# A change to a kernel

A Trainium2 kernel in Tile. Each change is traced through the code before it is run; then its result is given, and at the end why.

## The inputs

From the reference program:

~~~python
D_MODEL = 1024
BATCH = 1
SEQ = 256
DEPTH = 2
GRID_W = 64
CTX_LEN = 256
CHUNK = 64
N_MIXERS = 2
RET_HEADS = 4
RET_QK = D_MODEL
RET_V = 2 * D_MODEL
RET_DK = RET_QK // RET_HEADS
RET_DV = RET_V // RET_HEADS
RET_IN = 2 * RET_QK + 2 * RET_V
GLA_HEADS = 4
GLA_K = D_MODEL // 2
GLA_V = D_MODEL
GLA_DK = GLA_K // GLA_HEADS
GLA_DV = GLA_V // GLA_HEADS
GLA_GATE_RANK = 16
GLA_TAU = 16.0
GLA_IN = 2 * GLA_K + 2 * GLA_V + 2 * GLA_GATE_RANK
D_FF = ((8 * D_MODEL // 3 + 255) // 256) * 256
N_EXPERTS = 8
TOP_K = 2
D_FF_EXPERT = 7 * D_MODEL // 2
ROPE_BASE = 10000.0
EPS = 1e-6
N_RET = (DEPTH + 1) // 2
N_GLA = DEPTH // 2
kernel_name = 'hybrid_retention_gla_moe_prefix_dit'
_drawn_inputs = setup_inputs
def setup_inputs(seed: int = 0) -> dict:
    key = jax.random.key(seed)
    keys = iter(jax.random.split(key, 32))
    f32 = jnp.float32
    d = D_MODEL
    def nrm(shape, scale):
        return jax.random.normal(next(keys), shape, f32) * scale
    base_decay = jnp.log(-jnp.log1p(-(2.0 ** (-5.0 - jnp.arange(RET_HEADS, dtype=f32)))))
    return {
        'x': nrm((BATCH, SEQ, d), 1.0),
        'c': nrm((BATCH, d), 1.0),
        'ctx': nrm((BATCH, CTX_LEN, d), 1.0),
        'c_ctx': nrm((d,), 1.0),
        'ada_w': nrm((DEPTH, d, 6 * d), 0.5 * d ** -0.5),
        'ada_b': nrm((DEPTH, 6 * d), 0.02),
        'norm_mix_g': 1.0 + nrm((DEPTH, d), 0.02),
        'norm_ffn_g': 1.0 + nrm((DEPTH, d), 0.02),
        'final_g': 1.0 + nrm((d,), 0.02),
        'ret_w_in': nrm((N_RET, d, RET_IN), d ** -0.5),
        'ret_log_decay': base_decay[None, None, :] + nrm((N_RET, 2, RET_HEADS), 0.1),
        'ret_gn_w': 1.0 + nrm((N_RET, RET_V), 0.02),
        'ret_gn_b': nrm((N_RET, RET_V), 0.02),
        'ret_w_out': nrm((N_RET, RET_V, d), RET_V ** -0.5),
        'gla_w_in': nrm((N_GLA, d, GLA_IN), d ** -0.5),
        'gla_w_gate_up': nrm((N_GLA, 2, GLA_GATE_RANK, GLA_K), GLA_GATE_RANK ** -0.5),
        'gla_b_gate': nrm((N_GLA, 2, GLA_K), 0.1),
        'gla_norm_g': 1.0 + nrm((N_GLA, GLA_V), 0.02),
        'gla_w_out': nrm((N_GLA, GLA_V, d), GLA_V ** -0.5),
        'ffn_w_gate': nrm((N_RET, d, D_FF), d ** -0.5),
        'ffn_w_up': nrm((N_RET, d, D_FF), d ** -0.5),
        'ffn_w_down': nrm((N_RET, D_FF, d), D_FF ** -0.5),
        'moe_w_router': nrm((N_GLA, d, N_EXPERTS), d ** -0.5),
        'moe_w_gate': nrm((N_GLA, N_EXPERTS, d, D_FF_EXPERT), d ** -0.5),
        'moe_w_up': nrm((N_GLA, N_EXPERTS, d, D_FF_EXPERT), d ** -0.5),
        'moe_w_down': nrm((N_GLA, N_EXPERTS, D_FF_EXPERT, d), D_FF_EXPERT ** -0.5),
    }
def setup_inputs(seed=0):
    import zlib
    import numpy as np
    out = dict(_drawn_inputs(seed))
    spreads = {}
    factors = {'norm_mix_g': 3.826,
     'norm_ffn_g': 4.301,
     'final_g': 3.003,
     'ret_gn_w': 8.0,
     'ret_gn_b': 8.0,
     'gla_b_gate': 5.438,
     'gla_norm_g': 8.0}
    for name, (base, spread) in spreads.items():
        noise = np.random.default_rng([zlib.crc32(name.encode()), seed]).standard_normal(out[name].shape)
        drawn = base * np.exp(spread * noise) if base else spread * noise
        out[name] = jnp.asarray(drawn.astype(out[name].dtype))
    for name, factor in factors.items():
        out[name] = (out[name] * factor).astype(out[name].dtype)
    return out
~~~

## The kernel

This version passes the check below. Parts that the changes do not touch are left out, as marked.

~~~python
from contextlib import ExitStack
from itertools import chain, cycle
import concourse.bass as bass
import concourse.tile as tile
from concourse import mybir
from concourse._compat import with_exitstack
F32 = mybir.dt.float32
F32R = mybir.dt.float32r
AF = mybir.ActivationFunctionType
OP = mybir.AluOpType
P = 128
D = 1024
KT = D // P
NTOK = 512
DFF = 2816
EPS = 1e-6
BUFS = {"raw": 4, "wlo": 3, "whi": 3}
STREAMS = ((0, slice(256, 512)), (1, slice(0, 256)))
@with_exitstack
def tile_hybrid(ctx: ExitStack, tc: tile.TileContext, a, out):
    nc = tc.nc
    cp = ctx.enter_context(tc.tile_pool(name="cp", bufs=1))
    wp = ctx.enter_context(tc.tile_pool(name="wp", bufs=3))
    state = {"pieces": 2}
    def held(ends=None):
        order = ExitStack()
        for ins in state.get("hold", ()) if ends is None else ends:
            order.enter_context(tc.issue_after(ins))
        return order
    def slot(kind, dt=F32R):
# ... lines 31 to 40 left out
    def wraw(src, cuts=None):
        k = src.shape[1]
        v = slot("raw", F32)[:, :k * src.shape[2]].rearrange("p (k n) -> p k n", k=k)
        with held(state.get("queue", ())):
            for ns in cuts or (slice(0, src.shape[2]),):
                i = nc.sync.dma_start(v[:, :, ns], src[:, :, ns])
        if "queue" in state:
            state["queue"] = [i.ins]
        return v
    def wsplit(src, lo_engine=nc.vector, cuts=None):
        if state.get("ready"):
            return state["ready"].pop(0)
        raw = wraw(src, cuts)
        k, n = src.shape[1:]
        hi, lo = (slot(kind)[:, :k * n].rearrange("p (k n) -> p k n", k=k) for kind in ("whi", "wlo"))
        with held():
            step = k // state["pieces"]
            for ns in cuts or (slice(0, n),):
                for ks in (slice(i, i + step) for i in range(0, k, step)):
                    state["split"] = nc.scalar.copy(hi[:, ks, ns], raw[:, ks, ns])
                    lo_engine.tensor_tensor(lo[:, ks, ns], raw[:, ks, ns], hi[:, ks, ns].bitcast(F32), OP.subtract)
        return hi, lo
    def rows(w, r0, nr, c0, ncol):
        return w[r0:r0 + nr, c0:c0 + ncol].rearrange("(k p) n -> p k n", p=P)
    def mm3(ps, lh, ll, rh, rl, first, last):
        nc.tensor.matmul(ps, lh, rh, start=first, stop=False)
        nc.tensor.matmul(ps, lh, rl, start=False, stop=False)
        nc.tensor.matmul(ps, ll, rh, start=False, stop=last)
    tp = ctx.enter_context(tc.tile_pool(name="tp", bufs=3))
# ... lines 70 to 76 stand in the diff
    nc.vector.memset(vec, 0.0)
    nc.sync.dma_start(vec[0:8, :], a["c"].rearrange("o (r p) -> (o r) p", p=P))
    nc.scalar.dma_start(vec[8:16, :], a["c_ctx"].rearrange("(r p) -> r p", p=P))
    nc.sync.dma_start(base, a["k_base"])
    nc.sync.dma_start(tokens[0], a["ctx"][0].rearrange("(t p) n -> p t n", p=P))
    nc.sync.dma_start(tokens[1], a["x"][0].rearrange("(t p) n -> p t n", p=P))
    nc.scalar.dma_start(adab, a["ada_b"].rearrange("l (r p) -> (l r) p", p=P))
# ... lines 84 to 88 left out
    ld = cp.tile([P, 2, 4], F32, name="ld")
    nc.scalar.dma_start(ld, a["ret_log_decay"][0].unsqueeze(0).to_broadcast([P, 2, 4]))
    ident = base[:, 0:128]
    sel2 = base[:, 128:130]
    ones = cp.tile([P, P], F32, name="ones")
    nc.vector.memset(ones, 1.0)
    inv = cp.tile([P, 1], F32, name="inv")
    nc.vector.memset(inv, 1.0 / D)
    epsc = cp.tile([P, 1], F32, name="epsc")
    nc.vector.memset(epsc, EPS)
# ... lines 99 to 101 left out
    hh = ap.tile([P, KT, NTOK], F32R, name="hh")
    hl = ap.tile([P, KT, NTOK], F32R, tag="hl", name="hl")
    vecT = cp.tile([P, 128], F32, name="vecT")
    wrt = cp.tile([P, KT, 8], F32, name="wrt")
    adabT = cp.tile([P, 96], F32, name="adabT")
    cT = cp.tile([P, KT, 32], F32, name="cT")
    nc.vector.memset(cT, 0.0)
    mods = [cp.tile([P, 48, 2], F32, name=f"mod{i}") for i in range(2)]
    def new_ps(name="ps", bufs=None, tag="ps"):
        return state["pp"].tile([P, 512], F32, tag=tag, name=name, bufs=bufs or state["banks"])
    def gain(layer, which, base_col, A=None, ks=slice(0, KT)):
        A = A or cp.tile([P, KT, 2], F32, name=f"A{layer}{which}")
        n = ks.stop - ks.start
        g = vecT[:, base_col + ks.start:base_col + ks.stop].unsqueeze(2).to_broadcast([P, n, 2])
        sc = mods[layer][:, which * 24 + 8 + ks.start:which * 24 + 8 + ks.stop, :]
        nc.vector.scalar_tensor_tensor(A[:, ks, :], sc, 1.0, g, OP.add, OP.mult)
        return A
    def ada_raw(layer, c, hf):
        return wraw(rows(a["ada_w"][layer], hf * 512, 512, c * 512, 512))
    def ada_cols(layer, c0, n):
        ada_flush()
        ps = new_ps("psada")
        raw = wraw(rows(a["ada_w"][layer], 0, D, c0, n))
# ... lines 125 to 128 left out
    def ada_chunk(layer, c):
        ada_flush()
        ps = new_ps("psada")
# ... lines 132 to 137 left out
    def ada_end(layer, c0, n, ps):
        parts = []
        for i in range(0, n, 256):
            parts.append(tp.tile([P, 256], F32, tag="acc", name="part", bufs=2))
            nc.scalar.copy(parts[-1], ps[:, i:i + 256])
        def finish():
            ps2 = new_ps("psada2")
            r, k = c0 // 128, n // 128
            for m in range(k):
                nc.tensor.matmul(ps2[:, 2 * m:2 * m + 2], parts[m // 2][:, m % 2 * 128:m % 2 * 128 + 128], sel2, start=True, stop=True)
            b = adabT[:, layer * 48 + r:layer * 48 + r + k].unsqueeze(2).to_broadcast([P, k, 2])
            nc.vector.tensor_tensor(mods[layer][:, r:r + k, :],
                                    ps2[:, 0:2 * k].rearrange("p (m s) -> p m s", s=2), b, OP.add)
        state["ada"] = finish
    def ada_flush():
        if state.get("ada"):
            state.pop("ada")()
    class Norm:
        def __init__(self, layer, which, A, stream):
            self.layer, self.which, self.A, (self.s, self.sl) = layer, which, A, stream
        def square(self, kt):
            if kt == 0:
                self.acc = tp.tile([P, 256], F32, tag="acc", name="acc", bufs=2)
            sq = self.acc if kt == 0 else tp.tile([P, 256], F32, tag="half", name="sq")
            nc.scalar.activation(sq, xs[self.s][:, kt, :], AF.Square)
            if kt == KT - 1:
                self.sq = sq
# ... lines 165 to 175 stand in the diff
            nc.vector.tensor_scalar(m, mean, scale, EPS, OP.mult, OP.add)
            self.ends = [nc.scalar.activation(t, m, AF.Sqrt).ins]
            nc.vector.reciprocal(r, t)
            nc.vector.tensor_tensor(u, m, r, OP.mult)
            nc.vector.tensor_tensor(u, u, r, OP.mult)
            nc.vector.tensor_scalar(u, u, -0.5, 1.5, OP.mult, OP.add)
            nc.vector.tensor_tensor(r, r, u, OP.mult)
            dg = tp.tile([P, 256], F32, tag="half", name="dg")
            for i in range(2):
                i = nc.vector.tensor_scalar(dg[:, i * 128:i * 128 + 128], ident, r[:, i:i + 1], None, OP.mult)
            self.ends.append(i.ins)
            self.dg = dg
        def spread(self):
            ps = new_ps("psr")[:, 0:256]
            nc.tensor.matmul(ps, ones, self.dg, start=True, stop=True)
            self.r = tp.tile([P, 256], F32, tag="rstd", name="rstd", bufs=2)
            nc.scalar.copy(self.r, ps)
        def apply(self, *kts):
            s, sl = self.s, self.sl
            A = self.A() if callable(self.A) else self.A
            for kt in kts:
                tmp = tp.tile([P, 256], F32, tag="half", name="tmp")
                B = mods[self.layer][:, self.which * 24 + kt, s:s + 1]
                nc.vector.scalar_tensor_tensor(tmp, xs[s][:, kt, :], A[:, kt, s:s + 1], self.r, OP.mult, OP.mult)
                nc.scalar.activation(hh[:, kt, sl], tmp, AF.Identity, bias=B)
                nc.vector.scalar_tensor_tensor(hl[:, kt, sl], tmp, B, hh[:, kt, sl].bitcast(F32), OP.add, OP.subtract)
        def all(self):
            for kt in range(KT):
                self.square(kt)
# ... lines 205 to 207 left out
    class Boundary:
        def __init__(self, layer, which, base_col, order):
            A = []
            def get():
                if not A:
                    A.append(gain(layer, which, base_col))
                return A[0]
            self.order = order
            self.first, self.second = (Norm(layer, which, get, st) for st in order)
        def before(self, part, mt):
            if part == 0:
                self.first.square(mt)
            else:
                self.second.square(mt)
                if mt == 0:
                    self.first.stat()
                if mt == 2:
                    self.first.spread()
                if mt >= 3:
                    self.first.apply(mt - 3)
                if mt == KT - 1:
# ... lines 229 to 237 left out
    def add_gated(mt, ps, layer, which, streams, off=0):
        for s, sl in streams:
            g = mods[layer][:, which * 24 + 16 + mt, s:s + 1]
            i = nc.vector.scalar_tensor_tensor(xs[s][:, mt, :], ps[:, sl.start - off:sl.stop - off], g, xs[s][:, mt, :],
                                               OP.mult, OP.add)
            state["added"] = i.ins
    with ExitStack() as ph:
# ... lines 245 to 247 left out
        ps = new_ps("psv")
        nc.tensor.transpose(ps[:, :16], vec[0:16, :], ident[:16, :16])
# ... lines 250 to 252 left out
        for st, t in zip(STREAMS[::-1], tokens):
            ss = tp.tile([P, 2], F32, tag="ss", name="ss", bufs=2)
            for i in range(2):
                nc.scalar.activation(junk, t[:, i, :], AF.Square, accum_out=ss[:, i:i + 1])
            norms.append(Norm(0, 0, None, st))
            norms[-1].root(ss, 1.0 / D)
        for kt in range(KT):
            ps = new_ps("psx")
            for tt in range(4):
                src = tokens[tt // 2]
                nc.tensor.transpose(ps[:, tt * 128:(tt + 1) * 128], src[:, tt % 2, kt * 128:(kt + 1) * 128], ident)
            nc.scalar.copy(xs[1][:, kt, :], ps[:, 0:256])
            nc.vector.tensor_copy(xs[0][:, kt, :], ps[:, 256:512])
        lat, cx = STREAMS
        def vectors():
            ps = new_ps("psv2")
            nc.tensor.transpose(ps[:, 128:224], adab, ident[:96, :96])
# ... lines 270 to 272 left out
        A = cp.tile([P, KT, 2], F32, name="A00")
# ... lines 274 to 295 left out
    for _ in steps:
# ... lines 297 to 307 left out
def retention(tc, nc, a, env, new_ps, wsplit, wraw, rows, mm3, add_gated, ada_chunk):
    hh, hl, vecT, ident, cp, tp, epsc = (env[k] for k in ("hh", "hl", "vecT", "ident", "cp", "tp", "epsc"))
    w_in = a["ret_w_in"][0]
    w_out = a["ret_w_out"][0]
    with ExitStack() as ph:
        rp = ph.enter_context(tc.tile_pool(name="rp", bufs=1, reuse_waits="tile"))
# ... lines 314 to 319 left out
            e = [tp.tile([P, NTOK], F32, tag="sq", bufs=2, name=f"e{i}")[:, :384] for i in range(2)]
# ... lines 321 to 326 left out
            e = [tp.tile([P, NTOK], F32, tag="sq", bufs=2, name=f"x{i}")[:, :384] for i in range(2)]
# ... lines 328 to 340 left out
        def qk_proj(h):
            res = []
            for which, c0 in (("q", h * 256), ("k", 3072 + h * 256)):
                wh, wl = wsplit(rows(w_in, 0, D, c0, 256))
                th, tl = pair([2, NTOK], which)
                for dt in range(2):
# ... lines 347 to 351 left out
                    t = tp.tile([P, NTOK], F32, tag="sq", bufs=2, name="t")
                    t, sw = (t[:, i:i + 256].rearrange("p (r c) -> p r c", r=4) for i in (0, 256))
                    src = ps[:, 256:512].rearrange("p (r c) -> p r c", r=4)
# ... lines 355 to 374 left out
                    t = tp.tile([P, NTOK], F32, tag="sq", bufs=2, name="t")[:, 0:qs.stop - qs.start]
# ... lines 376 to 400 left out
        def pv(pc, pl, v):
            o = [rp.tile([P, 4, 256], F32, tag="o", name="o", bufs=2) for _ in range(2)]
            for tt in range(4):
                ps = new_ps()
                src = [[t[:, jt, tt * 128:tt * 128 + 128] for t in pc] + [jt] for jt in range(2)]
# ... lines 406 to 437 left out
        def gated(h, o, g):
            oh, ol = [], []
            for ft in range(4):
# ... lines 441 to 444 left out
                u = tp.tile([P, NTOK], F32, tag="sq", bufs=2, name="u")
# ... lines 446 to 448 left out
                oh.append(rp.tile([P, NTOK], F32R, tag="g", name="oh", bufs=4))
# ... lines 450 to 455 left out
        def out_proj(h, oh, ol):
            ws = [wsplit(rows(w_out, h * 512, 512, nh * 512, 512)) for nh in range(2)]
            parts = [STREAMS] if h < 3 else [STREAMS[1:], STREAMS[:1]]
            for n, part in enumerate(parts):
                cols = slice(min(sl.start for _, sl in part), max(sl.stop for _, sl in part))
# ... lines 461 to 479 left out
        for _ in steps:
# ... lines 481 to 511 left out
def ffn(tc, nc, a, env, new_ps, wsplit, rows, mm3, add_gated):
    ada_chunk = env["ada_chunk"]
    hh, hl, tp = (env[k] for k in ("hh", "hl", "tp"))
    wg, wu, wd = (a["ffn_w_" + n][0] for n in ("gate", "up", "down"))
    with ExitStack() as ph:
        fp = ph.enter_context(tc.tile_pool(name="fp", bufs=2, reuse_waits="tile"))
        nc.sync.dma_start(env["wrt"], a["moe_w_router"][0].rearrange("(k p) e -> p k e", p=P))
        def up(c):
            ws = [wsplit(rows(w, 0, D, c * 256, 256)) for w in (wg, wu)]
            ah = fp.tile([P, 2, NTOK], F32R, tag="ah", name="ah")
            al = fp.tile([P, 2, NTOK], F32R, tag="al", name="al")
            banks = [[new_ps(), new_ps()] for _ in range(2)]
            for part, cols in enumerate([slice(0, 256), slice(256, 512)] if c == 0 else [slice(0, 512)]):
                ts = [tp.tile([P, NTOK], F32, tag="sq", bufs=2, name="t")[:, cols] for _ in range(2)]
# ... lines 526 to 541 left out
        def down(cs, acts):
            ws = [wsplit(rows(wd, c * 256, 256, 0, D)) for c in cs]
            last = len(cs) > 1
            for n, part in enumerate([[st] for st in env["edge2"].order] if last else [STREAMS]):
                cols = slice(min(sl.start for _, sl in part), max(sl.stop for _, sl in part))
                for mt in range(KT):
# ... lines 548 to 550 left out
                    for ft in range(k):
                        wh, wl = ws[ft // 2]
                        ah, al = acts[ft // 2]
# ... lines 554 to 570 left out
def gla(tc, nc, a, env, new_ps, wsplit, rows, mm3, add_gated):
    hh, hl, tp, vecT, ident, epsc = (env[k] for k in ("hh", "hl", "tp", "vecT", "ident", "epsc"))
# ... lines 573 to 575 left out
    with ExitStack() as ph:
        gp = ph.enter_context(tc.tile_pool(name="gp", bufs=1, reuse_waits="tile"))
# ... lines 578 to 583 left out
        one = gp.tile([P, 256], F32, name="one")
        nc.gpsimd.memset(one, 1.0)
        rr = env["ap"].tile([P, KT, 256], F32, tag="x1", name="rr")
        slot = env["slot"]("raw", F32)
# ... lines 588 to 613 left out
        def k_proj(ws, dst, cols, after=None):
# ... lines 615 to 708 left out
        def v_proj(p, res):
            if p == 0:
                v0.append(gp.tile([P, 4, 512], F32, tag="v", name="v0"))
# ... lines 712 to 737 left out
        def pv(p, pd, po, pc, v):
            os = [t[:, 2 * p:2 * p + 2, :] for t in (q, kl)]
            ss = gc.tile([P, 4], F32, tag="ss", name="ss", bufs=2)
            for it in range(2):
                ps = new_ps()
                ts = slice(it * 128, it * 128 + 128)
                for h in range(2):
                    src = [(pc[:, h, jt, ts], jt) for jt in range(2)]
# ... lines 746 to 749 left out
                for h in range(2):
                    nc.scalar.copy(os[it][:, h, :], ps[:, h * 256:h * 256 + 256])
                    sq = tp.tile([P, 256], F32, tag="half", name="sq")
                    nc.scalar.activation(sq, ps[:, h * 256:h * 256 + 256], AF.Square,
                                         accum_out=ss[:, it * 2 + h:it * 2 + h + 1])
            return os, ss
        def normed(os, ss):
            t = gc.tile([P, 4], F32, tag="t4", name="t")
            r = gc.tile([P, 4], F32, tag="r4", name="r")
            u = gc.tile([P, 4], F32, tag="u4", name="u")
            nc.vector.tensor_scalar(ss, ss, 1.0 / 256.0, EPS, OP.mult, OP.add)
            with tc.issue_after(last[0]):
                nc.scalar.activation(t, ss, AF.Sqrt)
            nc.vector.reciprocal(r, t)
            nc.vector.tensor_tensor(u, ss, r, OP.mult)
            nc.vector.tensor_tensor(u, u, r, OP.mult)
            nc.vector.tensor_scalar(u, u, -0.5, 1.5, OP.mult, OP.add)
            nc.vector.tensor_tensor(r, r, u, OP.mult)
            for it in range(2):
                nc.vector.tensor_tensor(os[it], os[it], r[:, 2 * it:2 * it + 2].unsqueeze(2).to_broadcast([P, 2, 256]), OP.mult)
            return os
        def gated(p, o, r):
# ... lines 772 to 774 left out
            for h in range(2):
                ps = new_ps()
                u = tp.tile([P, NTOK], F32, tag="sq", bufs=2, name="u")
# ... lines 778 to 786 left out
                nc.scalar.copy(oh[:, 2 * h:2 * h + 2, :], uv)
                nc.vector.tensor_sub(ol[:, 2 * h:2 * h + 2, :], uv, oh[:, 2 * h:2 * h + 2, :].bitcast(F32))
            return oh, ol
        def out_weights(p):
            return [wsplit(rows(w_out, p * 512, 512, nh * 512, 512)) for nh in range(2)]
        def out_proj(ws, oh, ol, then=None):
            if then:
                then(-1)
            for mt in range(KT):
                ps = new_ps()
                ms = slice(mt % 4 * 128, mt % 4 * 128 + 128)
                wh, wl = ws[mt // 4]
                for ft in range(4):
                    mm3(ps[:, :256], wh[:, ft, ms], wl[:, ft, ms], oh[:, ft, :], ol[:, ft, :], ft == 0, ft == 3)
                add_gated(mt, ps, 1, 0, STREAMS[:1], off=256)
                if then:
                    then(mt)
                yield
        wk = [wsplit(rows(w_in, 0, D, 1536 + p * 256, 256)) for p in range(2)]
        run(k_proj(wk, kl, lat, env["edge2"].after))
        wa = env["wraw"](rows(w_in, 0, D, 3072, 32))
        wh = gp.tile([P, 2048], F32R, tag="v", name="wa")
        wh, wl = (wh[:, i:i + 768].rearrange("p (k c n) -> p k c n", k=KT, c=3) for i in (0, 768))
        wa = wa.unsqueeze(2).to_broadcast([P, KT, 3, 32])
        nc.scalar.copy(wh, wa)
# ... lines 812 to 814 left out
        aT = gp.tile([98, NTOK], F32R, name="aT")
        state = env["state"]
        state["hold"] = env["edge2"].second.ends
        with env["held"]():
            nc.scalar.copy(wuh, wup)
            nc.vector.scalar_tensor_tensor(wuh[64:98], wuh[64:98].bitcast(F32), env["base"][64:98, 130:131], wup[64:98],
                                           OP.mult, OP.add)
            for i in range(2):
                nc.scalar.copy(aT[96:98, i * 256:i * 256 + 256], one[96:98, :])
        def a_proj(cols):
            ps = new_ps()[0:96, 0:256]
            for kt in range(KT):
                mm3(ps, wh[:, kt, :], wl[:, kt, :], hh[:, kt, cols], hl[:, kt, cols], kt == 0, kt == KT - 1)
            nc.scalar.copy(aT[0:96, cols], ps)
            nc.vector.tensor_sub(aT[32:64, cols], ps[32:64, :], aT[32:64, cols].bitcast(F32))
# ... lines 830 to 833 left out
        state.pop("hold")
        run(k_proj(wk, kc, slice(0, 256)))
        a_proj(slice(0, 256))
        gc = ph.enter_context(tc.tile_pool(name="gc", bufs=1, reuse_waits="tile"))
        v, r, s0, s1, v0 = [], [], [], [], []
        def context_gates():
            gates(slice(0, 256), (0, 1))
# ... lines 841 to 844 left out
        o = pv(0, *s0, v[0])
        weave(chain(v_proj(1, v), r_proj(1, r)), level, 12, 8)
        g = [gated(0, normed(*o), r[0])]
        o = pv(1, *s1, v[1])
# ... lines 849 to 857 left out
        g.append(gated(1, normed(*o), r[1]))
# ... lines 859 to 861 left out
def moe(tc, nc, a, out, env, new_ps, wsplit, rows, mm3):
    hh, ap, tp, ident, mods = (env[k] for k in ("hh", "ap", "tp", "ident", "mods"))
    xT = env["xs"][0]
    wrt = env["wrt"]
    E, FE, FC = 8, 3584, 512
    NC = FE // FC
    lat = slice(256, 512)
    wg, wu, wd = (a["moe_w_" + n][0] for n in ("gate", "up", "down"))
    def sel(w, e):
        return w[e] if isinstance(e, int) else w[bass.ds(e, 1), :, :].rearrange("e k n -> (e k) n")
    with ExitStack() as ph:
        mp = ph.enter_context(tc.tile_pool(name="mp", bufs=1, reuse_waits="tile"))
        xp = ph.enter_context(tc.tile_pool(name="xp", bufs=2))
        env["state"]["more"] = {"raw": (mp, 3), "wlo": (mp, 0), "whi": (mp, 0)}
        km = mp.tile([P, 320], F32, name="km")
        xl = mp.tile([P, 2, D], F32, name="xl")
        g2b = mp.tile([P, D], F32, name="g2b")
        state = env["state"]
# ... lines 880 to 896 stand in the diff
            nc.vector.tensor_tensor(u, u, r, OP.mult)
            nc.vector.tensor_scalar(u, u, -0.5, 1.5, OP.mult, OP.add)
            nc.vector.tensor_tensor(r, r, u, OP.mult)
            return r
        def spread_row(col, dst):
            ps = new_ps()
            for k in range(4):
# ... lines 904 to 956 stand in the diff
                spare = state["spare"]
                xr = ap.tile([P, 2048], F32, tag="x1", name="xr")
                start = ["a", "b", *spare, lambda: xr, "b", "b", "a", "a", "a"]
                state["plan"]["raw"] = chain(["b", "b", "a", "a", "a"], 2 * start, cycle(["a", "b", "b", "b", "a", "a", "a"]))
                state["ada_raw"] = [env["ada_raw"](1, 11, hf) for hf in range(2)]
                env["ada_chunk"](1, 11)
                ps = new_ps()
                for kt in range(KT):
# ... lines 965 to 989 stand in the diff
        state["ready"] = ready
        lg = mp.tile([P, 2, E], F32, name="lg")
# ... lines 992 to 1012 stand in the diff
        mine = lg.unsqueeze(3).to_broadcast([P, 2, E, E])
        nc.vector.tensor_tensor(gt, other, mine, OP.is_gt)
# ... lines 1015 to 1048 stand in the diff
            for hf in range(2):
                spread_row(lambda k: mods[1][:, 40 + 4 * hf + k, 0:1], g2b[:, hf * 512:hf * 512 + 512])
        env["p0"].close()
        env["state"]["pp"] = ph.enter_context(tc.tile_pool(name="pm", bufs=8, space=bass.MemoryType.PSUM, reuse_waits="tile"))
# ... lines 1053 to 1059 stand in the diff
                xs.append(ap.tile([P, KT, NTOK], F32R, tag="hl", name="xb"))
            G = GG[:, 4 * odd:4 * odd + 2, 0:w].rearrange("p t (e s) -> p t e s", e=n)
            GT = GG[:, 4 * odd + 2:4 * odd + 2 + n, :].rearrange("p e (t s) -> p e t s", t=2)
            gs = xp.tile([P, n], F32, tag="gs", name="gs")
            xh, xw = (xs[1 - odd][:, :, i:i + w].rearrange("p k (e s) -> p k e s", e=n) for i in (0, 256))
            def onehot():
                for tt in range(2):
                    for e in range(n):
                        (nc.gpsimd if tt else nc.vector).tensor_scalar(G[:, tt, e, :], iota, p_col(tt, e), None, OP.is_equal)
            def turned():
                ps = new_ps()
                for e in range(n):
                    for tt in range(2):
                        nc.tensor.matmul(ps[:, e:e + 1], G[:, tt, e, :].bitcast(F32), g_col(tt, e),
                                         start=tt == 0, stop=tt == 1)
                nc.vector.tensor_copy(gs, ps[:, 0:n])
                ps = new_ps()
                for e in range(n):
                    for tt in range(2):
                        c = (e * 2 + tt) * 128
# ... lines 1080 to 1093 stand in the diff
            return w[:, k, n * 512:n * 512 + 512]
        def up(e, c, xh, xw, mid=()):
            pss = []
            for w in (wg, wu):
                ps = new_ps()
                for hf in range(2):
                    wh, wl = wsplit(rows(sel(w, e), hf * 512, 512, c * FC, FC))
                    for k in range(4):
                        kt = hf * 4 + k
                        mm3(ps, xh[:, kt, :], xw[:, kt, :], wh[:, k, :], part(wl, k, 0), kt == 0, kt == KT - 1)
                    if mid and w is wg and hf == 0:
                        mid[0]()
                pss.append(ps)
                t = tp.tile([P, NTOK], F32, tag="sq", bufs=2, name="t") if w is wg else t
                if w is wg:
# ... lines 1109 to 1112 left out
        def turn(t):
            ps = new_ps()
            for k in range(4):
                nc.tensor.transpose(ps[:, k * 128:k * 128 + 128], t[:, k * 128:k * 128 + 128], ident)
            ah = xp.tile([P, 4, P], F32R, tag="ah", name="ah")
            al = xp.tile([P, 4, P], F32R, tag="al", name="al")
            pv = ps.rearrange("p (k s) -> p k s", k=4)
            nc.scalar.copy(ah, pv)
            nc.vector.tensor_sub(al, pv, ah.bitcast(F32))
            return ah, al
        def down(e, c, ah, al, y):
            for hf in range(2):
                wh, wl = wsplit(rows(sel(wd, e), c * FC + hf * 256, 256, 0, D))
                for k in range(2):
                    ft = hf * 2 + k
                    for nh in range(2):
                        ns = slice(nh * 512, nh * 512 + 512)
                        mm3(y[nh], ah[:, ft, :], al[:, ft, :], wh[:, k, ns], part(wl, k, nh),
                            c == 0 and ft == 0, c == NC - 1 and ft == 3)
        def scale(y, gs):
            yh, yl = (yy[:, 4 * i:4 * i + 4, :] for i in range(2))
            for nh in range(2):
                ns, rs = slice(nh * 512, nh * 512 + 512), slice(2 * nh, 2 * nh + 2)
                t = tp.tile([P, NTOK], F32, tag="sq", bufs=2, name="t")
                nc.vector.scalar_tensor_tensor(t, y[nh], gs, g2b[:, ns], OP.mult, OP.mult)
                t = t.rearrange("p (a n) -> p a n", a=2)
                nc.scalar.copy(yh[:, rs, :], t)
                nc.vector.tensor_sub(yl[:, rs, :], t, yh[:, rs, :].bitcast(F32))
            return yh, yl
        def scatter(GT, ys, tt, nh):
            ns, rs = slice(nh * 512, nh * 512 + 512), slice(2 * nh, 2 * nh + 2)
# ... lines 1144 to 1146 left out
            nc.vector.tensor_tensor(xl[:, tt, ns], xl[:, tt, ns], ps, OP.add)
        def new_y():
            return [new_ps("y", 2, "y") for _ in range(2)]
        ex = {}
        todo = []
        def scattered(e, y):
# ... lines 1153 to 1167 stand in the diff
            for p in pieces[5:9]:
                p()
        todo += [late, pieces[9]]
        items = [(e, c) for e in range(E) for c in range(NC)]
        prev, y = None, None
        for e, c in items:
# ... lines 1174 to 1176 left out
            if e % 2 == 1 and c == 1 and e + 1 < E:
                todo += gathered(e + 1)
            if prev is None:
                t = up(e, c, ex[e][0], ex[e][1], [rest])
                state.pop("hold")
            else:
# ... lines 1183 to 1185 left out
                for _ in range(-(-len(todo) // max(1, NC - c)) if e or c > 3 else 0):
# ... lines 1187 to 1195 left out
        down(E - 1, NC - 1, *turn(prev[2]), y)
        for p in todo + scattered(E - 1, y):
# ... lines 1198 to 1201 left out
        with tc.If(many > 128):
            nc.vector.tensor_scalar(pos, pos, -128.0, None, OP.add)
            with tc.For_i(0, E, 1) as e:
                pieces, res = gather(lambda tt, i: pos[:, tt, 0:1], lambda tt, i: gate[:, tt, 0:1], 1)
                for p in pieces:
                    p()
                x, xlo, gs, GT = res[0]
                y = new_y()
                for c in range(NC):
                    down(e, c, *turn(up(e, c, x, xlo)), y)
                ys = scale(y, gs)
                for i in range(4):
                    scatter(GT, ys, i // 2, i % 2)
                for t in (pos, gate):
                    r = mp.tile([P, 2, E], F32, tag="rot", name="rot")
                    nc.vector.tensor_copy(r[:, :, 0:E - 1], t[:, :, 1:E])
                    nc.vector.tensor_copy(r[:, :, E - 1:E], t[:, :, 0:1])
                    nc.vector.tensor_copy(t, r)
# ... lines 1220 to 1229 stand in the diff
            nc.sync.dma_start(out[0, tt * 128:tt * 128 + 128, :], o)
_INS = ['x', 'c', 'ctx', 'c_ctx', 'ada_w', 'ada_b', 'norm_mix_g', 'norm_ffn_g', 'final_g',
        'ret_w_in', 'ret_log_decay', 'ret_gn_w', 'ret_gn_b', 'ret_w_out',
        'gla_w_in', 'gla_w_gate_up', 'gla_b_gate', 'gla_norm_g', 'gla_w_out',
        'ffn_w_gate', 'ffn_w_up', 'ffn_w_down',
        'moe_w_router', 'moe_w_gate', 'moe_w_up', 'moe_w_down']
# ... lines 1236 to 1250 stand in the diff
    for at, t in ((0, np.arange(4)), (4, np.arange(64))):
        ang = (t.astype(f)[None, :] * freq[p % 64][:, None]).astype(f)
        rope[:, 0, at:at + len(t)] = np.cos(ang)
        rope[:, 1, at:at + len(t)] = np.sin(ang) * np.where(p < 64, -1.0, 1.0)[:, None]
    rel = (np.arange(384) - 128)[None, :] - p[:, None]
    tab = np.zeros((P, 5, 384), f)
    tab[:, 0] = rel
    tab[:, 1] = np.maximum(rel, 0)
    tab[:, 2] = np.maximum(-rel, 0)
    tab[:, 3] = rel >= 0
    tab[:, 4] = rel <= 0
    km = np.zeros((P, 320), f)
    km[:, 0:128] = np.triu(np.ones((P, P)), 1)
    km[:, 128:256] = np.arange(P)[None, :]
    km[:, 256:320] = (np.arange(8)[None, :] < np.arange(8)[:, None]).reshape(64)
    j, i = np.arange(P)[:, None], np.arange(P)[None, :]
    lvl = np.zeros((P, 7, 128), f)
    for n, w in enumerate((64, 32, 16, 8, 4, 2, 1)):
        lvl[:, n] = (j // (2 * w) == i // (2 * w)) & (j // w != i // w)
    return {"k_moe": km, "k_lvl": lvl.reshape(P, 896), "k_base": base, "k_rope": rope, "k_ret": tab}
def kernel(**inputs):
    import numpy as np
# ... lines 1273 to 1276 left out
    for name, v in {**{n: inputs[n] for n in _INS}, **constants()}.items():
        v = np.ascontiguousarray(v)
# ... lines 1279 to 1285 left out
~~~

## The check

Each version is built for the chip and then run in the instruction-level simulator with its race detector on. The run must end, and the outputs must be finite and agree with the reference within bounds. A version can fail by a data race, a semaphore race, a deadlock, NaN or inf, wrong values, a read of memory that it has not written, or a refusal by the build. The simulator fills memory that was never written with NaN and refuses most reads of bytes that still belong to an earlier tile. Tile gives a tile its slot at its first write; tiles of one tag take their slots in the order in which the code first writes them, while other ready work may be reordered; a deadlock over slots is found when the kernel is built.

## Change 1, to the kernel above

~~~diff
--- before.py
+++ after.py
@@ -70,7 +70,7 @@
     pro = ExitStack()
     pr = pro.enter_context(tc.tile_pool(name="pr", bufs=1, reuse_waits="tile"))
     tokens = [pr.tile([P, 2, D], F32, name=n) for n in ("tok_ctx", "tok_lat")]
-    base = cp.tile([P, 141], F32, name="base")
+    base = cp.tile([P, 131], F32, name="base")
     junk = pr.tile([P, D], F32, name="junk")
     small = pr.tile([P, 256], F32, name="small")
     vec, adab = small[:, 0:128], small[0:96, 128:256]
@@ -165,11 +165,13 @@
             elif kt:
                 nc.gpsimd.tensor_tensor(self.acc, self.acc, sq, OP.add)
         def stat(self):
+            self.root(self.mean(), 1.0)
+        def mean(self):
             ps = new_ps("psms")
             for i in range(2):
                 for t in (self.acc, self.sq):
                     nc.tensor.matmul(ps[:, i:i + 1], t[:, i * 128:i * 128 + 128], inv, start=t is self.acc, stop=t is self.sq)
-            self.root(ps[:, 0:2], 1.0)
+            return ps[:, 0:2]
         def root(self, mean, scale):
             w = tp.tile([P, 8], F32, tag="rs", name="rs", bufs=2)
             m, t, r, u = (w[:, 2 * i:2 * i + 2] for i in range(4))
@@ -880,17 +882,16 @@
         nc.gpsimd.dma_start(km, a["k_moe"])
         upper, iota, tri = km[:, 0:128], km[:, 128:256], km[:, 256:320].rearrange("p (e f) -> p e f", e=E)
         one = env["ones"]
-        pick = mp.tile([P, 2], F32R, name="pick")
-        nc.vector.tensor_copy(pick, env["base"][:, 139:141])
+        up01, one01 = (mp.tile([P, P], F32R, name=n) for n in ("up01", "one01"))
+        nc.gpsimd.tensor_copy(up01, upper)
+        nc.gpsimd.tensor_copy(one01, one)
         A = env["gain"](1, 1, 40, mp.tile([P, KT, 2], F32, name="A11"))
         aw = mp.tile([P, KT, E], F32, name="aw")
         nc.vector.tensor_tensor(aw, wrt, A[:, :, 0:1].to_broadcast([P, KT, E]), OP.mult)
         w3 = mp.tile([P, 4, 2], F32, name="w3")
-        def rstd(parts):
+        def rstd(mean):
             m, t, r, u = (w3[:, i, :] for i in range(4))
-            if len(parts) > 1:
-                nc.vector.tensor_tensor(m, *parts, OP.add)
-            nc.vector.tensor_scalar(m, m if len(parts) > 1 else parts[0], 1.0 / D, EPS, OP.mult, OP.add)
+            nc.vector.tensor_scalar(m, mean, EPS, None, OP.add)
             state["root"] = nc.scalar.activation(t, m, AF.Sqrt).ins
             nc.vector.reciprocal(r, t)
             nc.vector.tensor_tensor(u, m, r, OP.mult)
@@ -904,53 +905,23 @@
                 nc.tensor.matmul(ps[:, k * 128:k * 128 + 128], col(k).to_broadcast([P, P]), ident, start=True, stop=True)
             nc.scalar.copy(dst, ps if len(dst.shape) == 2 else ps.rearrange("p (a n) -> p a n", a=dst.shape[1]))
         us = [new_ps() for _ in range(2)]
-        ss = mp.tile([P, 2, 2], F32, name="ss")
         def route(kt):
             for tt in range(2):
                 nc.tensor.matmul(us[tt][:, 0:E], xT[:, kt, tt * 128:tt * 128 + 128], aw[:, kt, :],
                                  start=kt == 0, stop=kt == KT - 1)
-        A_b = [g2b[:, 512 * q:512 * q + 512] for q in range(2)]
-        B_b = [xp.tile([P, 512], F32, tag="ah", name="ab") for _ in range(2)]
-        cols = tp.tile([P, 256], F32, tag="acc", name="cols", bufs=2)[:, 0:P]
-        cv = cols.rearrange("p (g c) -> p g c", c=32)[:, :, 0:KT]
-        nc.gpsimd.memset(cols, 0.0)
-        for i, src in enumerate((A[:, :, 0], mods[1][:, 24:32, 0])):
-            nc.gpsimd.tensor_copy(cv[:, i::2], src.unsqueeze(1).to_broadcast([P, 2, KT]))
-        diag = []
-        def diagonals():
-            ps = new_ps()[:, 0:P]
-            nc.tensor.transpose(ps, cols, ident)
-            for q in range(2):
-                t = tp.tile([P, NTOK], F32, tag="sq", bufs=2, name="t")
-                R = xp.tile([P, 512], F32R, tag="al", name="R")
-                nc.vector.tensor_tensor(t.rearrange("p (k f) -> p k f", k=4), ps.unsqueeze(1).to_broadcast([P, 4, P]),
-                                        env["base"][:, 131 + 4 * q:135 + 4 * q].unsqueeze(2).to_broadcast([P, 4, P]), OP.mult)
-                nc.scalar.copy(R, t)
-                nc.vector.tensor_sub(R[64:128], t[64:128], R[64:128].bitcast(F32))
-                diag.append(R)
-        def rows_of_h():
-            for q in range(2):
-                for i, dst in enumerate((A_b[q], B_b[q])):
-                    ps = new_ps()
-                    nc.tensor.matmul(ps, pick[:, i:i + 1].to_broadcast([P, P]), diag[q], start=True, stop=True)
-                    nc.scalar.copy(dst, ps)
         th = mp.tile([P, 2, D], F32R, name="th")
-        xa, turned = [], []
+        turned = []
+        norm = env["Norm"](1, 1, A, STREAMS[0])
         def turn_tokens(q):
-            qs = slice(q * 512, q * 512 + 512)
             for tt in range(2):
                 ps = new_ps()
                 for k in range(4):
                     i = nc.tensor.transpose(ps[:, k * 128:k * 128 + 128], xT[:, q * 4 + k, tt * 128:tt * 128 + 128], ident)
-                nc.scalar.activation(th[:, tt, qs], ps, AF.Square, accum_out=ss[:, q, tt:tt + 1])
                 turned.append(ps)
             return i.ins
         def keep_tokens(q):
             for tt, ps in enumerate(turned[2 * q:2 * q + 2]):
                 (nc.scalar.copy if q else nc.vector.tensor_copy)(xl[:, tt, q * 512:q * 512 + 512], ps)
-                if q == 0:
-                    xa.append(tp.tile([P, NTOK], F32, tag="sq", bufs=2, name="xa"))
-                    nc.vector.tensor_tensor(xa[tt], ps, A_b[q], OP.mult)
         cb = mp.tile([P, E], F32, name="cb")
         def then(mt):
             if mt < 0:
@@ -965,25 +936,23 @@
                     nc.tensor.matmul(ps[:, 0:E], mods[1][:, 24 + kt, 0:1].to_broadcast([P, P]), wrt[:, kt, :],
                                      start=kt == 0, stop=kt == KT - 1)
                 nc.scalar.copy(cb, ps[:, 0:E])
-                diagonals()
                 ready.append(wsplit(rows(sel(wg, 0), 0, 512, 0, FC)))
-            if mt == 4:
-                rows_of_h()
+            else:
+                if mt == 0:
+                    env["ada_flush"]()
+                norm.square(mt)
             if mt == 5:
                 turn_tokens(0)
-                for kt in range(4):
-                    route(kt)
-                ready.append(wsplit(rows(sel(wg, 0), 512, 512, 0, FC), nc.gpsimd))
+                ready.append(wsplit(rows(sel(wg, 0), 512, 512, 0, FC)))
         state["pieces"] = 1
         ready = []
         env["tail"](then)
-        i = turn_tokens(1)
+        for kt in range(KT):
+            route(kt)
+        r = rstd(norm.mean())
+        turn_tokens(1)
         with env["held"]([state["added"]]):
             keep_tokens(0)
-        with env["held"]([i]):
-            for kt in range(4, KT):
-                route(kt)
-        r = rstd([ss[:, 0, :], ss[:, 1, :]])
         with env["held"]([state["root"]]):
             ready.append(wsplit(rows(sel(wu, 0), 0, 512, 0, FC), nc.gpsimd))
             keep_tokens(1)
@@ -992,21 +961,17 @@
         for tt in range(2):
             nc.vector.scalar_tensor_tensor(lg[:, tt, :], us[tt][:, 0:E], r[:, tt:tt + 1], cb, OP.mult, OP.add)
         tl = mp.tile([P, 2, D], F32R, name="tl")
-        def hidden(q):
+        def normed(q):
             qs = slice(512 * q, 512 * q + 512)
             for tt in range(2):
-                if q == 0:
-                    t = xa[tt]
-                    nc.vector.scalar_tensor_tensor(t, t, r[:, tt:tt + 1], B_b[q], OP.mult, OP.add)
-                else:
-                    t = tp.tile([P, NTOK], F32, tag="sq", bufs=2, name="t")
-                    nc.vector.scalar_tensor_tensor(t, xl[:, tt, qs], r[:, tt:tt + 1], A_b[q], OP.mult, OP.mult)
-                    nc.vector.tensor_tensor(t, t, B_b[q], OP.add)
-                i = nc.scalar.copy(th[:, tt, qs], t)
-                state["hold"] = [i.ins, nc.vector.tensor_sub(tl[:, tt, qs], t, th[:, tt, qs].bitcast(F32)).ins]
+                rt = r[:, tt:tt + 1]
+                i = nc.scalar.activation(th[:, tt, qs], xl[:, tt, qs], AF.Copy, scale=rt)
+                state["hold"] = [i.ins, nc.vector.scalar_tensor_tensor(tl[:, tt, qs], xl[:, tt, qs], rt,
+                                                                       th[:, tt, qs].bitcast(F32), OP.mult, OP.subtract).ins]
         gt = mp.tile([P, 2, E, E], F32, name="gt")
         eq = mp.tile([P, 2, E, E], F32, name="eq")
-        selm = mp.tile([P, 2, E], F32, name="selm")
+        selm = mp.tile([P, 2, E], F32R, name="selm")
+        left = mp.tile([P, 2, E], F32, name="left")
         gate = mp.tile([P, 2, E], F32, name="gate")
         mx = mp.tile([P, 2], F32, name="mx")
         other = lg.unsqueeze(2).to_broadcast([P, 2, E, E])
@@ -1015,34 +980,32 @@
         nc.vector.tensor_tensor(eq, other, mine, OP.is_equal)
         nc.vector.tensor_tensor(eq, eq, tri.unsqueeze(1).to_broadcast([P, 2, E, E]), OP.mult)
         nc.vector.tensor_tensor(gt, gt, eq, OP.add)
-        nc.vector.tensor_reduce(selm, gt, mybir.AxisListType.X, OP.add)
-        chosen = nc.vector.tensor_scalar(selm, selm, 1.5, None, OP.is_lt)
+        nc.vector.tensor_reduce(left, gt, mybir.AxisListType.X, OP.add)
+        chosen = nc.vector.tensor_scalar(selm, left, 1.5, None, OP.is_lt)
+        nc.vector.tensor_scalar(left, left, 1.5, None, OP.is_gt)
         with env["held"]([chosen.ins]):
-            hidden(0)
+            normed(0)
         pos = mp.tile([P, 2, E], F32, name="pos")
         ps = new_ps()
-        nc.tensor.matmul(ps[:, 0:8], upper, selm[:, 0, :], start=True, stop=True)
-        nc.tensor.matmul(ps[:, 8:16], one, selm[:, 0, :], start=True, stop=False)
-        nc.tensor.matmul(ps[:, 8:16], upper, selm[:, 1, :], start=False, stop=True)
-        pv = pos.rearrange("p t e -> p (t e)")
-        nc.vector.scalar_tensor_tensor(pv, ps[:, 0:16], 1.0, selm.rearrange("p t e -> p (t e)"), OP.add, OP.mult)
-        nc.vector.tensor_scalar(pv, pv, -1.0, None, OP.add)
+        nc.tensor.matmul(ps[:, 0:8], up01, selm[:, 0, :], start=True, stop=True)
+        nc.tensor.matmul(ps[:, 8:16], one01, selm[:, 0, :], start=True, stop=False)
+        nc.tensor.matmul(ps[:, 8:16], up01, selm[:, 1, :], start=False, stop=True)
+        nc.vector.scalar_tensor_tensor(pos, left, 4096.0, ps[:, 0:16].rearrange("p (t e) -> p t e", t=2), OP.mult, OP.add)
         cmax = mp.tile([1, 1], F32, name="cmax")
         cint = mp.tile([1, 1], mybir.dt.int32, name="cint")
         def late():
             with env["held"](held):
                 late_work()
         def late_work():
-            env["ada_flush"]()
             ps = new_ps()
-            nc.tensor.matmul(ps[:, 0:8], one, selm[:, 0, :], start=True, stop=False)
-            nc.tensor.matmul(ps[:, 0:8], one, selm[:, 1, :], start=False, stop=True)
+            nc.tensor.matmul(ps[:, 0:8], one01, selm[:, 0, :], start=True, stop=False)
+            nc.tensor.matmul(ps[:, 0:8], one01, selm[:, 1, :], start=False, stop=True)
             nc.vector.tensor_reduce(cmax, ps[0:1, 0:8], mybir.AxisListType.X, OP.max)
             nc.vector.tensor_copy(cint, cmax)
             nc.vector.tensor_reduce(mx, lg, mybir.AxisListType.X, OP.max)
             nc.vector.tensor_tensor(gate, lg, mx.unsqueeze(2).to_broadcast([P, 2, E]), OP.subtract)
             nc.scalar.activation(gate, gate, AF.Exp)
-            nc.vector.tensor_tensor(gate, gate, selm, OP.mult)
+            nc.vector.tensor_tensor(gate, gate, selm.bitcast(F32), OP.mult)
             nc.vector.tensor_reduce(mx, gate, mybir.AxisListType.X, OP.add)
             nc.vector.reciprocal(mx, mx)
             nc.vector.tensor_tensor(gate, gate, mx.unsqueeze(2).to_broadcast([P, 2, E]), OP.mult)
@@ -1053,7 +1016,7 @@
         env["state"]["banks"] = 6
         xs = [hh]
         GG = ap.tile([P, KT, 256], F32R, tag="x0", name="GG")
-        def gather(p_col, g_col, n, eng=nc.scalar.copy):
+        def gather(p_col, g_col, n):
             w = n * 128
             odd = state["pair"] = 1 - state.get("pair", 0)
             if not odd and len(xs) < 2:
@@ -1080,14 +1043,16 @@
                         nc.tensor.transpose(ps[:, c:c + 128], G[:, tt, e, :].bitcast(F32), ident)
                 nc.scalar.copy(GT, ps[:, 0:n * 256].rearrange("p (e t s) -> p e t s", e=n, t=2))
             def piece(kt):
-                ps = new_ps()
+                ps = new_ps()[:, 0:w]
                 ks = slice(kt * 128, kt * 128 + 128)
-                for o, src in ((0, th), (w, tl)):
-                    for tt in range(2):
-                        nc.tensor.matmul(ps[:, o:o + w], src[:, tt, ks], G[:, tt].rearrange("p e s -> p (e s)"),
-                                         start=tt == 0, stop=tt == 1)
-                nc.scalar.copy(xh[:, kt].rearrange("p e s -> p (e s)"), ps[:, 0:w])
-                eng(xw[:, kt].rearrange("p e s -> p (e s)"), ps[:, w:2 * w])
+                for n, (src, tt) in enumerate(((th, 0), (th, 1), (tl, 0), (tl, 1))):
+                    nc.tensor.matmul(ps, src[:, tt, ks], G[:, tt].rearrange("p e s -> p (e s)"), start=n == 0, stop=n == 3)
+                t = tp.tile([P, 256], F32, tag="half", name="t")[:, 0:w]
+                x, xlo = (v[:, kt].rearrange("p e s -> p (e s)") for v in (xh, xw))
+                At, Bt = A[:, kt, 0:1], mods[1][:, 24 + kt, 0:1]
+                nc.scalar.activation(x, ps, AF.Identity, bias=Bt, scale=At)
+                nc.vector.tensor_scalar(t, ps, At, Bt, OP.mult, OP.add)
+                nc.vector.tensor_sub(xlo, t, x.bitcast(F32))
             pieces = [onehot] + [lambda kt=kt: piece(kt) for kt in range(KT)] + [turned]
             return pieces, [(xh[:, :, e, :], xw[:, :, e, :], gs[:, e:e + 1], GT[:, e]) for e in range(n)]
         def part(w, k, n):
@@ -1153,15 +1118,14 @@
             ys = scale(y, ex[e][2])
             return [lambda tt=tt, nh=nh: scatter(ex[e][3], ys, tt, nh) for tt in range(2) for nh in range(2)]
         def gathered(e):
-            pieces, res = gather(lambda tt, i: pos[:, tt, e + i:e + i + 1], lambda tt, i: gate[:, tt, e + i:e + i + 1], 2,
-                                 nc.scalar.copy)
+            pieces, res = gather(lambda tt, i: pos[:, tt, e + i:e + i + 1], lambda tt, i: gate[:, tt, e + i:e + i + 1], 2)
             for i in range(2):
                 ex[e + i] = res[i]
             return pieces
         pieces = gathered(0)
         for p in pieces[:5]:
             p()
-        hidden(1)
+        normed(1)
         yy = ap.tile([P, KT, 256], F32R, tag="x1", name="yy")
         held = state["hold"]
         def rest():
@@ -1220,10 +1184,12 @@
         slot = env["slot"]
         fg = slot("raw", F32)[:, :D]
         nc.scalar.dma_start(fg, a["final_g"].unsqueeze(0).to_broadcast([P, D]))
+        ss = mp.tile([P, 2], F32, name="ss")
         for tt in range(2):
             sq = slot("raw", F32)[:, :D]
-            nc.scalar.activation(sq, xl[:, tt, :], AF.Square, accum_out=ss[:, 0, tt:tt + 1])
-        r = rstd([ss[:, 0, :]])
+            nc.scalar.activation(sq, xl[:, tt, :], AF.Square, accum_out=ss[:, tt:tt + 1])
+        nc.vector.tensor_scalar(ss, ss, 1.0 / D, None, OP.mult)
+        r = rstd(ss)
         for tt in range(2):
             o = slot("raw", F32)[:, :D]
             nc.vector.scalar_tensor_tensor(o, xl[:, tt, :], r[:, tt:tt + 1], fg, OP.mult, OP.mult)
@@ -1236,15 +1202,13 @@
 def constants():
     import numpy as np
     f = np.float32
-    base = np.zeros((P, 141), f)
+    base = np.zeros((P, 131), f)
     base[64:98, 130] = -1.0
     base[96, 130] = 0.0
     base[:, 0:128] = np.eye(P)
     for g in range(4):
         for s in range(2):
             base[32 * g + s, 128 + s] = 1.0
-    base[:, 139:141] = np.arange(P)[:, None] % 64 // 32 == np.arange(2)[None, :]
-    base[:, 131:139] = np.arange(P)[:, None] % 32 == np.arange(8)[None, :]
     p = np.arange(P)
     freq = (f(10000.0) ** (-(np.arange(64, dtype=f)) / f(64))).astype(f)
     rope = np.zeros((P, 2, 68), f)
~~~

### Trace

1. Hunks in order.
 - `base` shrinks from `[P, 141]` to `[P, 131]` in `cp`.
 - `Norm.stat` is divided into `stat` and `mean`.
 - In `moe`, `pick` goes, `up01` and `one01` (F32R, 512 B each) come into `mp`, and `rstd` takes a finished mean.
 - `ss`, `cols`, `diagonals`, `rows_of_h` and `xa` go. A `Norm(1, 1, A, STREAMS[0])` squares in `then`, `ada_flush` moves to mt 0, and all routing follows the tail.
 - `hidden` becomes `normed`, holding x·r without gain or shift. `selm` becomes F32R, `left` is new, and `pos` is encoded differently.
 - `piece` accumulates four matmuls in one bank range and applies gain and shift afterwards, with a new `half` tile.
 - The tail of the kernel gets a late `ss [P, 2]`. `constants` returns a 131-column `base`.

2. Is any removed column of `base` still read? The readers printed are `ident` (0:128), `sel2` (128:130) and `[64:98, 130:131]`. Columns 131:139 and 139:141 were read only by `diagonals` and `pick`, both removed. The array and the tile both have 131 columns, so `nc.sync.dma_start(base, a["k_base"])` matches in shape.

3. Are `up01` and `one01` legal and written in time? `nc.gpsimd.tensor_copy(up01, upper)` reads `km`, filled by the DMA above it; `one` is `env["ones"]`, set by memset. Both are SBUF, so the Trainium skill's ban on GpSimd in PSUM is not met. GpSimd already produces F32R in `wsplit(..., nc.gpsimd)`. The names differ through `name=n`, the same form as `tokens`, so two slots exist. In the three position matmuls both operands are F32R, and the values 0 and 1 survive rounding. The moving width is 8.

4. `env["Norm"]` needs that key. The line that builds `env` is left out. It already carries local functions such as `gain`, `held` and `ada_flush`, and `Norm` is defined in the same scope as they are. No printed line contradicts the key.

5. The `acc` tag has two slots. At `then(-1)`, `env["ada_chunk"](1, 11)` runs; its middle is left out, but `ada_end` for n=512 makes two `part` tiles and sets `state["ada"]`. Could the Square of mt 0 wait for a slot that is freed only by a later flush? At mt 0 the order is `env["ada_flush"]()` and then `norm.square(mt)`. The flush emits four matmuls that read both parts, and these wait only for scalar copies emitted earlier. The Square then takes a slot freed by those PE reads, so there is no cycle. The old `cols` tile of this tag is gone.

6. Does the flush still precede its readers? With c0=5632, r=44 and k=4, it writes `mods[1][:, 44:48]`. `late_work` reads columns 40 to 47 in `spread_row`, after the tail. The flush removed from `late_work` has therefore been replaced by an earlier one.

7. `square`, trip by trip. At mt 0, `acc` = xs[0][:,0]². At mt 1 to 6, `sq` comes from `half` (3 slots) and GpSimd adds it to `acc`. At mt 7, `self.sq = sq` and no add is made. Each call follows `add_gated(mt, ...)`, which writes exactly `xs[0][:, mt, :]`, so the final residual is squared. `mean` adds `acc` and `sq` by matmul with `inv` = 1/1024. Both groups of `psms` are in one bank, but group i=0 has stopped before i=1 starts. The second start clears bits and not data, which is harmless, as the Trainium skill on PSUM states.

8. `rstd(norm.mean())` now only adds EPS; 1/D is already inside `inv`. In the last call `ss` is multiplied by 1.0/D first. Both are the same quantity as before, once each.

9. PSUM slots at the end of `then`: `turned[0:2]` are first written at mt 5, then two projection banks, then `us[0]` and `us[1]` at `route(0)`, then `psms`, then `turned[2:4]`. The bank count of that phase is on a left-out line. Tiles that must stay together are at most turned 0 and 1, the two `us`, and turned 2 and 3: six, as before. `psms` is released by the first vector operation of `rstd`, which depends on nothing after it in PE order. With eight banks the ninth allocation takes a projection bank freed by `add_gated`. Even with six banks, `psms` and the projection banks come free without the later transposes. No cycle is found.

10. Weight slots: whi has 3. The two output weights and the first `ready` fill them. The second `ready`, at mt 5, waits for `ws[0]`, last read at mt 3. The lo engine is now vector, whose earlier `add_gated` operations are already ahead of it. The count of raw requests is unchanged: two ada halves and the same `ready` calls, so the plan does not shift.

11. `normed`: th = round(x·r) on ScalarE with a [P,1] scale, and tl = x·r − th on VectorE. The Trainium skill on ScalarE allows a per-partition pointer scale. `xl` comes from `keep_tokens(0)` before `normed(0)`, and from `keep_tokens(1)` before `normed(1)`. th was formerly first written as Square scratch; its first write is now real data. `pieces[:5]` is the one-hot and kt 0 to 3, which read only columns 0:512, those written by `normed(0)`.

12. Positions: `left` counts better experts; selected means below 1.5. Then `selm` is 0/1, and `left` becomes its complement in a later operation, after `chosen` has read it. `pos` = 4096·left + rank, so a selected token gets its rank and others at least 4096. `iota` runs 0 to 127, so the others never match. After `pos - 128` they are at least 3968, again no match, and selected ranks below 128 turn negative. Only one tensor input is in PSUM, as the Trainium skill on PSUM requires for VectorE.

13. `piece`: start at n=0 and stop at n=3 sums th and tl rows gathered by G. Local `n` shadows the expert count, but `w` was computed outside, and `G[:, tt]` needs no count. The result is A·(x·r)+B, the same hidden row. An empty slot now gives B instead of 0; does it leak? Its column of G is zero, so `gs` and its row of GT are zero, and the scaled row adds nothing. Values stay finite.

14. In `piece`, ScalarE and VectorE both read one bank; reads against reads collide per the Trainium skill on PSUM. Tile's bank tracker serializes two engines in one bank of a tensor, which closes the question. The tile `t` is 256 wide, cut to 128 in the loop, and the two pointer scalars share one dtype (F32), as VectorE requires.

15. Space: before padding, `mp` gains 512+512+64+8 bytes and loses 8+16, about 1.05 KiB, while `cp` loses 40 bytes. The total cannot be formed from the printed lines. The `xp` tags `ah` and `al` keep their sizes through `turn`. `g2b` and `sq` only lose users.

16. Weighing: no fault follows from the printed lines. The riskiest new access is the `acc` tile of `norm.square(0)` against the pending ada parts, closed by `env["ada_flush"]()` directly before it. What remains open is the small growth of `mp` and the unseen `env` line. The forecast is a pass.

Verdict before the run: it passes the check (chance of passing: 82 in 100).

### Result

The version passed the check.

## Why change 1 passed

A near version deadlocked:

~~~text
DeadlockException: Deadlock detected!
Tile acc_8403 (needed by I-8404, InstActivation from kernel.py::162) is waiting for a slot of tag 'acc' (without tag= or offset=, a tile's tag is its name) of pool 'tp' (bufs=2); all of that tag's slots are held by part_8369, part_8371.
Tile sq_8470 (needed by I-8471, InstActivation from kernel.py::162) is waiting for a slot of tag 'half' of pool 'tp' (bufs=3); all of that tag's slots are held by sq_8419, sq_8436, sq_8453.
[cut]
~~~

From that version to this one:

~~~diff
--- before.py
+++ after.py
@@ -939,4 +939,6 @@
                 ready.append(wsplit(rows(sel(wg, 0), 0, 512, 0, FC)))
             else:
+                if mt == 0:
+                    env["ada_flush"]()
                 norm.square(mt)
             if mt == 5:
@@ -996,5 +998,4 @@
                 late_work()
         def late_work():
-            env["ada_flush"]()
             ps = new_ps()
             nc.tensor.matmul(ps[:, 0:8], one01, selm[:, 0, :], start=True, stop=False)
~~~

The weakest place is the `acc` tag, which has two slots (`bufs=2`). `then(-1)` calls `env["ada_chunk"](1, 11)`, and `ada_end` fills both slots with `part` tiles. Their last readers are the four matmuls inside `finish`, which run only when `ada_flush` calls it. `norm.square(0)` then needs an `acc` slot. This version calls `env["ada_flush"]()` at `mt == 0`, directly before that square, so the parts' readers precede the tile that needs their slot.

The near version left the flush in `late_work`. Its message shows the result: `acc_8403`, needed by the activation I-8404, waits for slots held by `part_8369` and `part_8371`. `sq_8470` waits as well, behind `sq_8419`, `sq_8436` and `sq_8453`, whose GpSimd adds into `self.acc` need the missing tile.

The rest of the cycle is likely as follows, since the message is cut. `late_work` comes after `norm.mean()`, whose matmuls read `acc`. The `held` block orders only its ScalarE and VectorE instructions behind `normed(1)`; the flush's matmuls write a `psada2` tile, whose tag is first written in code order, after the tiles of `piece`, which need `r` through `normed(0)`. The flush therefore could not free the parts first.

The rule comes from the message and the stated slot rule: a tile waits until a slot of its tag is released. The column order also holds, because the flush still writes `mods[1][:, 44:48]` before `spread_row` reads them.

On a chip. No chip run of this version is shown, and a pass in the simulator leaves that open.

The trace in hindsight. Step 5 decided it: it named the pending parts and the flush before the square, and the near version's message confirms that pairing.

Step 5 has one false phrase: the flush matmuls "wait only for scalar copies emitted earlier". They also write `ps2 = new_ps("psada2")`, so they need a free PSUM slot; the pass shows that one comes free.

The pass settles the `Norm` key of step 4, the PSUM slots of step 9 and the `mp` space of step 15, whose net growth recounts to 1072 bytes before padding. Steps 4, 9 and 15 rested partly on left-out lines.

To carry over. When a change takes a new tile from a tag whose slots are held by tiles awaiting a deferred reader, check that the deferred reader is emitted before the new tile's first write or depends on nothing that waits for that tile, and that its own slots can come free.
